# A change to a kernel

A Trainium2 kernel in Tile. Each change is traced through the code before it is run; then its result is given, and at the end why.

## The inputs

From the reference program:

~~~python
D_MODEL = 1024
BATCH = 1
SEQ = 256
DEPTH = 4
GRID_W = 64
CTX_LEN = 256
N_MIXERS = 3
N_A = (DEPTH + 2) // 3
N_B = (DEPTH + 1) // 3
N_C = DEPTH // 3
NORM_EPS = 1e-6
ROPE_BASE = 10000.0
Q_BLOCK = 128
NEG_INF = -1e30
MOD_GAIN = 0.5
A_HEADS = 8
A_Q_RANK = 512
A_KV_RANK = 256
A_NOPE = 128
A_ROPE = 64
A_VDIM = 128
A_WIDTH = A_HEADS * A_VDIM
A_IN = A_Q_RANK + A_KV_RANK + A_ROPE + A_WIDTH
B_HEADS = 16
B_KV_HEADS = 4
B_GROUP = B_HEADS // B_KV_HEADS
B_HDIM = 64
B_WINDOW = 128
B_BLOCK = 128
B_WIDTH = B_HEADS * B_HDIM
B_KVW = B_KV_HEADS * B_HDIM
B_IN = B_WIDTH + 2 * B_KVW + B_WIDTH
C_WIDTH = D_MODEL
C_ORDER = 2
C_SHORT = 3
C_BANDS = 16
C_EMB = 1 + 2 * C_BANDS
C_FFN = 64
C_TARGET = 1e-2
C_FAST = 0.3
C_SLOW = 1.5
C_MIN_DECAY = math.log(C_TARGET) / C_SLOW
C_MAX_DECAY = math.log(C_TARGET) / C_FAST
C_FILTER_GAIN = 0.1
C_IN = (C_ORDER + 1) * C_WIDTH + C_WIDTH
DEPTH_2 = 1
CHUNK = 64
D_POOL = D_MODEL // 2
POOL_WINDOWS = (2, 4, 8, 16)
D_MLSTM = D_MODEL // 2
def setup_inputs(seed=0):
    out = dict(first_inputs(seed))
    for name, value in second_inputs(seed + 1).items():
        if name != "x":
            out[name + "_2"] = value
    return out
def setup_inputs(seed=0):
    import zlib
    import numpy as np
    out = dict(_drawn_inputs(seed))
    spreads = {}
    factors = {'g_pre': 4.435,
     'g_post': 3.992,
     'a_g_q': 8.0,
     'a_g_kv': 3.86,
     'b_sink': 8.0,
     'c_conv_b': 3.661,
     'c_f_freq': 8.0,
     'b_rg_2': 15.549,
     'b_re_2': 41.656,
     'g_head_2': 4.256,
     'pool_scale_2': 3.17}
    for name, (base, spread) in spreads.items():
        noise = np.random.default_rng([zlib.crc32(name.encode()), seed]).standard_normal(out[name].shape)
        drawn = base * np.exp(spread * noise) if base else spread * noise
        out[name] = __import__('jax').numpy.asarray(drawn.astype(out[name].dtype))
    for name, factor in factors.items():
        out[name] = (out[name] * factor).astype(out[name].dtype)
    return out
~~~

## The kernel

This version passes the check below. Parts that the changes do not touch are left out, as marked.

~~~python
import math
from contextlib import ExitStack
import numpy as np
import concourse.bass as bass
import concourse.tile as tile
from concourse import mybir
from concourse._compat import with_exitstack
F32 = mybir.dt.float32
F32R = mybir.dt.float32r
BF16 = mybir.dt.bfloat16
I32 = mybir.dt.int32
AF = mybir.ActivationFunctionType
# ... lines 13 to 16 left out
P = 128
# ... lines 18 to 23 left out
_C_SIZES = [
    ("ident", 128), ("ropec", 128), ("ropes", 128), ("causal", 128),
# ... lines 26 to 35 left out
def _constants():
# ... lines 37 to 42 left out
    put("ident", np.eye(P))
# ... lines 44 to 81 left out
    zt[:33] = z.T
    deltas = np.abs(np.linspace(MIN_DECAY, MAX_DECAY, 1024, dtype=f32))
    dec = np.exp((-t * deltas).astype(f32).astype(np.float64)).astype(f32)
    dec = dec.reshape(P, 2, 1024)
    return {
        "k_const": c,
        "k_dft": np.ascontiguousarray(dft),
# ... lines 89 to 94 stand in the diff
        E = stack.enter_context
        self.pers = E(tc.tile_pool(name="pers", bufs=1))
        self.sm = E(tc.tile_pool(name="sm", bufs=4))
        self.ps = E(tc.tile_pool(name="ps", bufs=1, space=PSUM))
        self.dram = E(tc.tile_pool(name="dram", bufs=1, space=DRAM))
        self.q = []
        self.pop = 0
        self.due = 0
    def open_a(self, stack):
        tc = self.tc
        E = stack.enter_context
        self.big = E(tc.tile_pool(name="big", bufs=25))
        self.rawp = E(tc.tile_pool(name="rawp", bufs=3))
        self.wp = E(tc.tile_pool(name="wp", bufs=10))
        self.tmp = E(tc.tile_pool(name="tmp", bufs=1))
    def acc(self):
        return self.ps.tile([P, 512], F32, tag="acc", bufs=4, name="acc")
    def tp(self):
        return self.ps.tile([P, 512], F32, tag="tp", bufs=2, name="tp")
    def oo(self):
        return self.ps.tile([P, 512], F32, tag="oo", bufs=2, name="oo")
    def t2(self, dt=F32):
        return self.tmp.tile([P, 512], dt, tag="t2", bufs=6, name="t2")
    def t4(self, dt=F32):
        return self.tmp.tile([P, 1024], dt, tag="t4", bufs=3, name="t4")
    def small(self, n=8, tag="sm"):
        return self.sm.tile([P, 8], F32, tag=tag, name=tag)[:, 0:n]
    def bigrows(self, n, dt=F32, width=512):
        per = 1024 // width
        tiles = [self.big.tile([P, 1024], dt, tag="S4", name="S4") for _ in range((n + per - 1) // per)]
        return _Rows(tiles, per, width)
    def bg(self, n=1):
        for _ in range(n):
            if self.q:
                self.q.pop(0)()
    def tick(self):
        if self.due >= 1:
            self.due -= 1
            self.bg()
# ... lines 134 to 136 left out
    def setup(self):
        nc, A = self.nc, self.A
# ... lines 139 to 153 left out
        self.ident = self.const("ident")
        self.cols = self.pers.tile([P, 3, P], F32, name="cols")
        self.colsf = self.cols.rearrange("p a b -> p (a b)")
        def turn(b):
            ps = self.tp()
            nc.tensor.transpose(ps[:, 0:P], rows[:, b, :], self.ident)
            nc.vector.tensor_copy(self.cols[:, b, :], ps[:, 0:P])
        turn(2)
# ... lines 162 to 165 left out
        th = self.sm.tile([P, 16], F32, tag="cth", bufs=1, name="cth")
        nc.scalar.activation(th, cc, AF.Tanh, scale=0.5)
# ... lines 168 to 175 left out
        for s in range(2):
            for t in range(2):
                self.resid.append(self.pers.tile([P, 1024], F32, name=f"res{t}") if s
                                  else self.bigrows(1, F32, 1024).at(0))
        def rest():
# ... lines 181 to 189 left out
            turn(0)
            turn(1)
# ... lines 192 to 196 left out
            nc.scalar.activation(self.identr, self.ident, AF.Copy)
            self.selr = self.pers.tile([P, 2, P], F32R, name="selr")
            nc.scalar.activation(self.selr.rearrange("p a b -> p (a b)"), c2[:, 256:512], AF.Copy)
# ... lines 200 to 202 left out
            nc.vector.tensor_copy(self.identb, self.ident)
# ... lines 204 to 214 left out
    def split(self, hi, lo, src):
        self.nc.scalar.activation(hi, src, AF.Copy)
        self.nc.vector.tensor_tensor(lo, src, hi.bitcast(F32), op=ALU.subtract)
    def wchunk(self, apf, kt, n, scales=None):
# ... lines 219 to 221 left out
        for k0 in range(0, kt, kp):
            m = min(kp, kt - k0)
            raw = self.rawp.tile([P, 1024], F32, tag="raw", name="raw")[:, 0:m * n]
            hi = self.wp.tile([P, 1024], F32R, tag="w4", name="w4")[:, 0:m * n]
            lo = self.wp.tile([P, 1024], F32R, tag="w4", name="w4")[:, 0:m * n]
            self.due += self.pop
            src = apf(k0, m)
            dst = raw.rearrange("p (k n) -> p k n", k=m)
            if len(src.shape) == 4:
                dst = dst.rearrange("p k (h c) -> p k h c", h=src.shape[2])
                for q in range(m):
                    nc.sync.dma_start(dst[:, q], src[:, q])
            else:
                nc.sync.dma_start(dst, src)
            if scales is None:
                self.split(hi, lo, raw)
            else:
                for q in range(m):
                    sl = slice(q * n, (q + 1) * n)
                    sc = scales(k0 + q)
                    nc.scalar.activation(hi[:, sl], raw[:, sl], AF.Copy, scale=sc)
                    nc.vector.scalar_tensor_tensor(lo[:, sl], raw[:, sl], sc, hi[:, sl].bitcast(F32),
                                                   op0=ALU.mult, op1=ALU.subtract)
            for q in range(m):
                out.append((hi[:, q * n:(q + 1) * n], lo[:, q * n:(q + 1) * n]))
        return out
    def wcols(self, ap2, c0, n, kt, scales=None):
        return self.wchunk(
            lambda k0, m: ap2[k0 * P:(k0 + m) * P, c0:c0 + n].rearrange("(k p) n -> p k n", p=P), kt, n, scales)
    def mm3(self, ps, lh, ll, rh, rl, start, stop):
        mm = self.nc.tensor.matmul
        mm(ps, lh, rh, start=start, stop=False)
        mm(ps, lh, rl, start=False, stop=False)
        mm(ps, ll, rh, start=False, stop=stop)
    def projT(self, w, act, tiles, evac, n=512, view=None):
        kt = len(w)
        v = view or (lambda a: a)
        for i in range(0, len(tiles), 2):
            pair = tiles[i:i + 2]
            accs = {}
            for k0 in range(0, kt, 4):
                self.tick()
                for t in pair:
                    if k0 == 0:
                        accs[t] = self.acc()
                    for k in range(k0, min(kt, k0 + 4)):
# ... lines 268 to 270 left out
                    if k0 + 4 >= kt:
                        evac(t, accs.pop(t))
    def tileF(self, w, act, f, cols, ps, pick=None):
# ... lines 274 to 281 left out
    def projF(self, w, act, c0, c1, nf, evac, split=False):
        cols = [(c0, c1)] if not split else [(c0, (c0 + c1) // 2), ((c0 + c1) // 2, c1)]
        if split:
            accs = [self.acc() for _ in range(nf)]
# ... lines 286 to 302 left out
    def sumsq(self, src, ss):
        self.nc.scalar.activation(self.junk[:, 0:src.free_size()], src, AF.Square, accum_out=ss)
    def mods(self, l):
        nc, A = self.nc, self.A
        m = {
            "mt": self.sm.tile([P, 2, 2, 8], F32, tag="mt", bufs=2, name="mt"),
            "G": self.sm.tile([P, 2, 8], F32, tag="mG", bufs=2, name="mG"),
        }
        def load(st, ci):
            c0 = ci * 256
            st["raw"] = []
            for kh in range(2):
                raw = self.rawp.tile([P, 1024], F32, tag="rawm", bufs=2, name="rawm").rearrange("p (k n) -> p k n", k=4)
                nc.sync.dma_start(raw, A["w_mod"][l][kh * 512:(kh + 1) * 512, c0:c0 + 256]
                                  .rearrange("(k p) n -> p k n", p=P))
                st["raw"].append(raw)
            if ci >= 8:
# ... lines 320 to 322 left out
                st["g"] = g[:, 0:256], g[:, 256:512]
# ... lines 324 to 326 left out
        def multiply(st, ci):
            ps = self.oo()[:, 0:256]
            for kh in range(2):
                for g in range(4):
                    nc.tensor.matmul(ps[32 * g:32 * g + 32], self.cond[:, 4 * kh + g, :], st["raw"][kh][:, g, :],
                                     start=kh == 0, stop=kh == 1)
            if ci < 8:
                st["ev"] = self.t2()[:, 0:256]
                nc.any.tensor_copy(st["ev"], ps)
            else:
                hl = self.t2(F32R)
                st["ev"] = hl[:, 0:256], hl[:, 256:512]
                self.split(*st["ev"], ps)
        def place(st, ci):
            ev = st["ev"]
            if ci < 8:
                tp = self.tp()[:, 0:256]
                for f in range(2):
                    nc.tensor.transpose(tp[:, f * P:(f + 1) * P], ev[:, f * P:(f + 1) * P], self.ident)
                kind, k0 = 1 - ci // 4, ci % 4 * 2
                for r in range(2):
                    o = m["mt"][:, kind, r, k0:k0 + 2]
                    nc.vector.tensor_reduce(
                        o, tp.rearrange("p (f g j) -> p f g j", f=2, g=4)[:, :, :, r], axis=AX.X, op=ALU.add)
# ... lines 351 to 356 left out
            else:
                gp, bb = st["g"]
                b = self.oo()
# ... lines 360 to 367 left out
        def item(ci):
            st = {}
            return [lambda: load(st, ci), lambda: multiply(st, ci), lambda: place(st, ci)]
# ... lines 371 to 373 left out
    def tr_split(self, src, s, nk, hi, lo, mod=None):
        nc = self.nc
        c = slice(s * 256, s * 256 + 256)
        for kp in range(0, nk, 2):
            ps = self.tp()
            for kk in range(2):
                for t in range(2):
                    nc.tensor.transpose(ps[:, kk * 256 + t * P:kk * 256 + (t + 1) * P],
                                        src[t][:, (kp + kk) * P:(kp + kk + 1) * P], self.ident)
# ... lines 383 to 386 left out
            else:
# ... lines 388 to 390 left out
                for kk in range(2):
                    k = kp + kk
                    nc.scalar.activation(t3[:, kk], ps3[:, kk], AF.Identity, scale=G[:, k:k + 1],
                                         bias=0.0 if Sh is None else Sh[:, k:k + 1])
                nc.any.tensor_copy(h, t3)
                nc.vector.tensor_tensor(l, t3, h.bitcast(F32), op=ALU.subtract)
# ... lines 397 to 479 left out
    def softmax(self, S, n, scale, head=None):
# ... lines 481 to 490 left out
        nc.scalar.activation(p, S, AF.Exp, scale=scale, bias=nm, accum_out=sm)
# ... lines 492 to 499 left out
    def pT(self, p2, nk):
        nc = self.nc
        PT = self.t4().rearrange("p (k n) -> p k n", k=4)
# ... lines 503 to 511 left out
        nc.scalar.activation(th, ps, AF.Tanh, scale=0.5)
        nc.vector.scalar_tensor_tensor(dst, th, 1.0, ps, op0=ALU.add, op1=ALU.mult)
    def mla(self, l, j, hh, hl, nxt):
        nc, A = self.nc, self.A
# ... lines 516 to 518 left out
        tiles = [0, 1, 2, 3] if full else [2, 3]
        q0 = 0 if full else 256
        scale = 192.0 ** -0.5
# ... lines 522 to 576 left out
        for hg in range(0, 8, 2):
# ... lines 578 to 587 left out
            for hx in range(2):
                h = hg + hx
                for s in streams:
# ... lines 591 to 599 left out
                    PT = self.pT(p2, n // P)
# ... lines 601 to 607 left out
        for half in range(2):
# ... lines 609 to 614 left out
    def swa(self, l, hh, hl, m):
        nc, A = self.nc, self.A
        act = lambda k: (hh.at(k), hl.at(k))
        w_in = A["b_w_in"][0]
        tiles = [0, 1, 2, 3]
        gate = [None, None]
        scale = 64.0 ** -0.5
# ... lines 622 to 654 left out
        for hp in range(8):
            if hp % 2 == 0:
                wg = self.wcols(w_in, 1536 + 128 * hp, 256, 8)
# ... lines 658 to 693 left out
        for half in range(2):
# ... lines 695 to 699 left out
    def load_dft(self):
        nc = self.nc
        raw = self.t4()
# ... lines 703 to 711 left out
        nc.vector.tensor_scalar(a, ps, b, freq, op0=ALU.add, op1=ALU.mult)
# ... lines 713 to 720 left out
    def filters(self):
        nc, A = self.nc, self.A
# ... lines 723 to 731 left out
        ps = self.tp()
# ... lines 733 to 735 left out
        ps = self.tp()
# ... lines 737 to 744 left out
        def part(o, u):
# ... lines 746 to 792 left out
            def item(d):
                st = {}
# ... lines 795 to 797 left out
    def hyena(self, l, hh, hl, m):
        nc, A = self.nc, self.A
# ... lines 800 to 803 left out
        def conv_short(ps, f):
# ... lines 805 to 811 left out
            tp = self.tp()
            uv = u.rearrange("p (s j par) -> p par s j", s=2, par=2)
            for par in range(2):
                for s in range(2):
                    q = 2 * par + s
                    nc.tensor.transpose(tp[:, q * P:(q + 1) * P], uv[:, par, s], self.ident)
            return tp.rearrange("p (q c) -> p q c", q=4)
        four = lambda a: a.rearrange("p (q c) -> p q c", q=4)
        S4 = lambda dt=F32: self.bigrows(1, dt, 1024).at(0)
        wload = lambda j, u: self.wcols(A["c_w_in"][0], j * 1024 + 256 * u, 256, 8)
        both = [(0, 512)]
        def proj(w, j, u, fl, dst, cols=both):
# ... lines 824 to 826 left out
            sl = slice(fl * P, fl * P + P)
# ... lines 828 to 831 left out
        def dft(o, u, z):
            K = S4()
# ... lines 834 to 836 left out
            for d in range(2):
                sp = []
                for par in range(2):
                    ps = self.acc()
                    q = slice(par * 512, par * 512 + 512)
                    self.mm3(ps, dh[:, 2 * d + par], dl[:, 2 * d + par], z[0][:, q], z[1][:, q], True, True)
                    sp.append(ps)
                x = self.t4()
                e = self.t2()
                nc.scalar.activation(e, sp[0], AF.Copy)
                nc.vector.tensor_tensor(x[:, 0:512], e, sp[1], op=ALU.add)
                a, b = (e, sp[1]) if d == 0 else (sp[1], e)
                nc.vector.tensor_tensor(x[:, 512:1024], a, b, op=ALU.subtract)
                X.append(x)
            def prod(eng, out, x, kind):
                for q in range(2):
                    h = slice(q * 512, (q + 1) * 512)
# ... lines 854 to 856 left out
            Ys, Y2 = S4(), S4()
# ... lines 858 to 860 left out
            nc.vector.tensor_tensor(Y2, X[0], Y2, op=ALU.subtract)
# ... lines 862 to 864 left out
            for d, Y in ((0, Y2), (1, Ys)):
                for par in range(2):
                    op = ALU.add if (d == 0) == (par == 0) else ALU.subtract
                    t = self.t2()
                    nc.vector.tensor_tensor(t, Y[:, 0:512], Y[:, 512:1024], op=op)
                    hl_ = S4(F32R)
                    h_, l_ = hl_[:, 0:512], hl_[:, 512:1024]
                    self.split(h_, l_, t)
                    ab.append((h_, l_))
            return ab
        def inv(ab):
            y = [self.oo() for _ in range(2)]
# ... lines 877 to 883 left out
        z = (S4(F32R), S4(F32R))
        wg = wload(3, 0)
        gate = self.bigrows(2)
        accs = [self.acc() for _ in range(4)]
        for s in range(2):
            for i in range(4):
                self.tileF((wz, wg)[i // 2], act, i % 2, [(s * 256, s * 256 + 256)], accs[i][:, s * 256:s * 256 + 256])
        for f in range(2):
            t = conv_short(accs[f], f)
            sl = slice(f * P, f * P + P)
            self.split(four(z[0])[:, :, sl], four(z[1])[:, :, sl], t)
            self.gate2(gate.at(f), accs[2 + f])
        for u in range(4):
            if u:
                wg = wload(3, u)
                gate = self.bigrows(2)
                for f in range(2):
                    ps = self.acc()
                    self.tileF(wg, act, f, both, ps)
# ... lines 903 to 905 left out
            gx0 = S4()
# ... lines 907 to 909 left out
            z1 = (S4(F32R), S4(F32R))
            for par in range(2):
                sl = slice(par * 512, par * 512 + 512)
# ... lines 913 to 916 left out
            gx1 = S4()
# ... lines 918 to 920 left out
            if u < 3:
                wz = wload(0, u + 1)
                z = (S4(F32R), S4(F32R))
# ... lines 924 to 927 left out
            z2 = self.t4()
            for par in range(2):
                sl = slice(par * 512, par * 512 + 512)
                nc.vector.tensor_tensor(z2[:, sl], y[par], gx1[:, sl], op=ALU.mult)
            for f in range(2):
                tp = self.tp()
                for q in range(4):
                    nc.tensor.transpose(tp[:, q * P:(q + 1) * P], four(z2)[:, q, f * P:(f + 1) * P], self.ident)
                gv = gate.at(f).rearrange("p (s j par) -> p par s j", s=2, par=2)
                for par in range(2):
                    nc.vector.scalar_tensor_tensor(
                        gv[:, par], tp[:, par * 256:par * 256 + 256].rearrange("p (s j) -> p s j", s=2), 0.5,
                        gv[:, par], op0=ALU.mult, op1=ALU.mult)
            gates.append(gate)
        for half in range(2):
            oh, ol = self.bigrows(4, F32R), self.bigrows(4, F32R)
            for i in range(2):
                self.split(oh.pair(2 * i), ol.pair(2 * i), gates[2 * half + i].pair(0))
            ohl.append((oh, ol))
        self.outproj(A["c_w_out"][0], ohl, [0, 1, 2, 3], m)
    def hybrid(self):
        nc, A = self.nc, self.A
# ... lines 950 to 953 left out
        T2 = [0, 1]
# ... lines 955 to 961 left out
        bif = self.sm.tile([64, 1], F32, tag="bif", bufs=1, name="bif")
        for i in range(2):
            nc.gpsimd.dma_start(bif[32 * i:32 * i + 4], A["b_if_2"][0:1, 4 * i:4 * i + 4].rearrange("a b -> b a"))
        pif = self.oo()[0:64, 0:256]
# ... lines 966 to 992 left out
        nc.vector.scalar_tensor_tensor(a[:, 128:384], f, 0.0, e, op0=ALU.min, op1=ALU.subtract)
        F = scan(a, ALU.add)
        nc.vector.tensor_tensor(gf[0:4], ig, F, op=ALU.subtract)
# ... lines 996 to 1003 left out
        tpg = self.tp()
        for t in T2:
            nc.tensor.transpose(tpg[:, t * 64:t * 64 + 64], gf[:, t * P:(t + 1) * P], self.ident[0:64, 0:64])
        gT = self.sm.tile([P, 2, 64], F32, tag="gT", bufs=1, name="gT")
        nc.vector.tensor_copy(gT.rearrange("p a b -> p (a b)"), tpg[:, 0:128])
        en = self.sm.tile([P, 2, 4], F32, tag="en", bufs=1, name="en")
        nc.scalar.activation(en, gT[:, :, 32:36], AF.Exp, scale=-1.0)
        qk = []
        for i, nm in enumerate(("conv_q", "conv_k")):
            rows = self.bigrows(4, F32, 256)
            qk.append(rows)
            def ev(fi, ps, rows=rows, nm=nm):
                u = ps[:, 0:256]
                y = self.t2()[:, 0:256]
                nc.scalar.activation(y, u, AF.Copy, scale=self.colap(nm, 12 + fi))
# ... lines 1019 to 1026 left out
        va = [self.bigrows(1, F32, 1024).at(0)[:, 0:528].rearrange("p (h c) -> p h c", h=4) for _ in T2]
        for t in T2:
            nc.gpsimd.memset(va[t][:, :, 128:129], 1.0)
        w = self.wcols(w_in, 1536, 512, 8)
        self.projT(w, act, T2, lambda t, ps: nc.any.tensor_copy(va[t][:, :, 0:128], ps.rearrange("p (h c) -> p h c", h=4)))
        hm2 = self.bigrows(2)
        hm = [hm2.at(t) for t in T2]
        nq = self.sm.tile([P, 2, 4], F32, tag="nq", bufs=1, name="nq")
# ... lines 1035 to 1037 left out
        for hp in range(0, 4, 2):
            num = [self.oo() for _ in T2]
            for hx in range(2):
                h = hp + hx
                nb = self.tp()[:, 0:256]
                nc.tensor.matmul(nb, self.ident[0:4, h:h + 1].broadcast_to([4, P]), nM, start=True, stop=True)
                ws = []
                for si in T2:
# ... lines 1046 to 1056 left out
                    ws.append(wt)
                sl = slice(hx * 129, hx * 129 + 129)
# ... lines 1059 to 1061 left out
            for t in T2:
# ... lines 1063 to 1077 left out
        def ev_u(g, ps):
            wnd = 2 << g
            bufs = []
            for _ in range(2):
                b = self.t2()[:, 0:272]
                nc.gpsimd.memset(b[:, 0:16], 0.0)
                bufs.append(b)
            nc.vector.tensor_copy(bufs[0][:, 16:272], ps[:, 0:256])
            a, b = bufs
# ... lines 1087 to 1092 left out
            nc.vector.scalar_tensor_tensor(dd, a[:, 16:272], 1.0 / wnd, ps[:, 0:256], op0=ALU.mult, op1=ALU.subtract)
            ic = self.const("invcnt")[:, g * 16:g * 16 + wnd - 1]
            nc.vector.tensor_tensor(dd[:, 0:wnd - 1], a[:, 16:15 + wnd], ic, op=ALU.mult)
            nc.vector.tensor_tensor(dd[:, 0:wnd - 1], dd[:, 0:wnd - 1], ps[:, 0:wnd - 1], op=ALU.subtract)
            yp = self.tp()[:, 0:256]
            nc.tensor.matmul(yp, wpl[:, g], dd, start=True, stop=True)
            sc = self.colap("pool_scale", g)
            nc.scalar.activation(ypr[0].at(g), yp, AF.Copy, scale=sc)
            nc.vector.scalar_tensor_tensor(ypr[1].at(g), yp, sc, ypr[0].at(g).bitcast(F32), op0=ALU.mult, op1=ALU.subtract)
# ... lines 1102 to 1107 left out
        so = [so2.at(t) for t in T2]
        def ev_o(t, ps):
            nc.scalar.activation(so[t], ps, AF.Tanh, scale=0.5)
            nc.vector.scalar_tensor_tensor(so[t], so[t], 1.0, ghb, op0=ALU.add, op1=ALU.mult)
        w = self.wcols(w_in, 2048, 512, 8)
        self.projT(w, act, T2, ev_o)
        for t in T2:
            mv = self.sm.tile([P, 4, 2], F32, tag="mv", bufs=2, name="mv")
            for h in range(4):
                st = self.small(6, "bn")
                nc.vector.bn_stats(st, hm[t][:, h * P:(h + 1) * P])
                nc.vector.bn_aggr(mv[:, h], st)
            v = self.small(4, "ln_v")
            nc.vector.tensor_scalar(v, mv[:, :, 1], EPS, None, op0=ALU.add)
            r = self.small(4, "ln_r")
            nc.gpsimd.tensor_tensor(r, v, self.nhalf[:, 0:4], op=ALU.pow)
            for h in range(4):
                x = hm[t][:, h * P:(h + 1) * P]
                nc.vector.tensor_scalar(x, x, mv[:, h, 0:1], r[:, h:h + 1], op0=ALU.subtract, op1=ALU.mult)
# ... lines 1127 to 1132 stand in the diff
            for i, (c0, wb, br) in enumerate(((2568, "w_br_a_2", ypr), (3592, "w_br_b_2", hmr))):
                th = {}
                def ev_g(t, ps):
                    th[t] = self.t2()
                    nc.scalar.activation(th[t], ps, AF.Tanh, scale=0.5)
                def ev_y(t, ps):
                    if i == 0:
                        nc.vector.scalar_tensor_tensor(mg[t][:, sl], th[t], 1.0, ps, op0=ALU.add, op1=ALU.mult)
                    else:
                        nc.vector.scalar_tensor_tensor(th[t], th[t], 1.0, ps, op0=ALU.add, op1=ALU.mult)
                        nc.vector.tensor_tensor(mg[t][:, sl], mg[t][:, sl], th[t], op=ALU.add)
                w = self.wcols(w_in, c0 + half * 512, 512, 8)
# ... lines 1145 to 1150 stand in the diff
        nc.sync.dma_start(self.wr[:, 0:8, 0:4], A["w_rg_2"][0].rearrange("(k p) c -> p k c", p=P))
        nc.sync.dma_start(self.wr[:, 0:8, 4:36], A["w_re_2"][0].rearrange("(k p) c -> p k c", p=P))
        nc.gpsimd.dma_start(self.wr[:, 8, 0:4], A["b_rg_2"].broadcast_to([P, 4]))
        nc.gpsimd.dma_start(self.wr[:, 8, 4:36], A["b_re_2"].broadcast_to([P, 32]))
        mr = (self.bigrows(8, F32R, 256), self.bigrows(8, F32R, 256))
        self.tr_split(mg, 0, 8, *mr)
        self.ss = [self.small(2, "hy_ss") for _ in T2]
        self.h2 = [self.t4() for _ in T2]
        h2T = self.bigrows(8, F32, 256)
        self.logits = [self.oo()[:, 0:36] for _ in T2]
        for half in range(2):
            sl = slice(half * 512, half * 512 + 512)
            def ev_m(t, ps):
# ... lines 1164 to 1166 left out
                self.sumsq(res[t][:, sl], self.ss[t][:, half:half + 1])
                tp = self.tp()
                for k in range(4):
                    nc.tensor.transpose(tp[:, k * P:(k + 1) * P], a[:, k * P:(k + 1) * P], self.ident)
                dst = h2T.tiles[half].rearrange("p (k n) -> p k n", k=4)[:, :, t * P:(t + 1) * P]
                nc.any.tensor_copy(dst, tp.rearrange("p (k n) -> p k n", k=4))
                for k in range(4 * half, 4 * half + 4):
                    nc.tensor.matmul(self.logits[t], h2T.at(k)[:, t * P:(t + 1) * P], self.wr[:, k],
                                     start=k == 0, stop=k == 7)
            w = self.wcols(A["w_out_2"][0], half * 512, 512, 8)
            self.projT(w, lambda k: (mr[0].at(k), mr[1].at(k)), T2, ev_m)
    def first_max(self, src, n, oh):
        nc = self.nc
        mx = self.sm.tile([P, 2], F32, tag="fm_m", bufs=4, name="fm_m")
        nc.vector.tensor_reduce(mx, src, axis=AX.X, op=ALU.max)
        eq = self.sm.tile([P, 2, 8], F32, tag="fm_e", bufs=2, name="fm_e")[:, :, 0:n]
        nc.vector.tensor_tensor(eq, src, mx.unsqueeze(2).broadcast_to([P, 2, n]), op=ALU.is_ge)
        io = bc(self.const("iota")[:, 0:n], 2)
        nc.vector.scalar_tensor_tensor(eq, eq, -64.0, io, op0=ALU.mult, op1=ALU.add)
        ix = self.sm.tile([P, 2], F32, tag="fm_i", bufs=4, name="fm_i")
# ... lines 1187 to 1216 stand in the diff
            nc.vector.tensor_tensor(r2[:, t:t + 1], self.ss[t][:, 0:1], self.ss[t][:, 1:2], op=ALU.add)
        r = self.rstd(r2, 1024, 2)
        lg = one("lg", 2, 36)
        for t in T2:
            nc.vector.scalar_tensor_tensor(lg[:, t], self.logits[t], r[:, t:t + 1], self.wr[:, 8],
                                           op0=ALU.mult, op1=ALU.add)
        hx = []
        for t in T2:
# ... lines 1225 to 1230 stand in the diff
        og = ohg.unsqueeze(3).broadcast_to(sh4)
        gmax = self.first_max(lg[:, :, 0:4], 4, ohg)
        eg = one("eg", 2, 4)
        nc.vector.tensor_tensor(eg, lg[:, :, 0:4], gmax.unsqueeze(2).broadcast_to([P, 2, 4]), op=ALU.subtract)
        nc.scalar.activation(eg, eg, AF.Exp)
        pg = one("pg", 2)
# ... lines 1237 to 1239 left out
        Am = self.sm.tile([P, 2, 32], BF16, tag="Am", bufs=1, name="Am")
# ... lines 1241 to 1247 left out
        nc.vector.tensor_tensor(e2, m2, m1, op=ALU.subtract)
# ... lines 1249 to 1251 left out
        nc.vector.tensor_tensor(by(Am), a8.unsqueeze(2).broadcast_to(sh4), og, op=ALU.mult)
# ... lines 1253 to 1257 left out
        for t in T2:
            hi, lo = hx[t]
            nc.vector.scalar_tensor_tensor(lo, self.h2[t], r[:, t:t + 1], hi.bitcast(F32), op0=ALU.mult, op1=ALU.subtract)
        ps = self.tp()
# ... lines 1262 to 1272 left out
        nc.vector.tensor_tensor(by(W), w8.unsqueeze(2).broadcast_to(sh4), og, op=ALU.mult)
# ... lines 1274 to 1278 left out
        flag = self.sm.tile([P, 1], I32, tag="flag", bufs=1, name="flag")
# ... lines 1280 to 1282 left out
        yacc = [[self.acc() for _ in range(2)] for _ in T2]
        iot = bc(self.const("iota"), 4)
        def group(grp):
            es = slice(4 * grp, 4 * grp + 4)
            Pm = []
            for t in T2:
                p = self.t2(F32R).rearrange("p (e u s) -> p e u s", e=4, u=2)
                for u in range(2):
# ... lines 1291 to 1298 stand in the diff
                    c = slice((kp + kk) * P, (kp + kk + 1) * P)
                    for i, t in enumerate(T2):
                        for part in range(2):
                            nc.tensor.matmul(ps[:, kk * 256:kk * 256 + 256], hx[t][part][:, c],
                                             Pm[t][:, :, 0],
# ... lines 1304 to 1310 stand in the diff
                    for t in T2:
                        nc.tensor.transpose(ps[:, e * 256 + t * P:e * 256 + (t + 1) * P].bitcast(F32R),
                                            dup(t, ep + e), self.identr)
                nc.any.tensor_copy(PT[:, ep:ep + 2], ps.rearrange("p (e n) -> p e n", e=2))
            ps = self.tp()
            for e in range(4):
                for t in T2:
                    nc.tensor.matmul(ps[:, e:e + 1], dup(t, e).bitcast(F32), W[:, t, 4 * grp + e:4 * grp + e + 1],
                                     start=t == 0, stop=t == 1)
            sw = self.small(4, "sw")
# ... lines 1321 to 1381 stand in the diff
            ss = self.small(4, "fi_ss")
            for hf in range(2):
                for t in T2:
                    x = res[t][:, hf * 512:hf * 512 + 512]
                    if add:
                        nc.vector.tensor_tensor(x, x, yacc[t][hf], op=ALU.add)
                    self.sumsq(x, ss[:, 2 * t + hf:2 * t + hf + 1])
# ... lines 1389 to 1392 left out
            for t in T2:
                y = self.t4()
# ... lines 1395 to 1398 left out
        with tc.If(rv > 0):
            h2T = self.bigrows(8, F32, 256)
            for t in T2:
                a = self.t4()
                nc.vector.tensor_tensor(a, hx[t][0].bitcast(F32), hx[t][1].bitcast(F32), op=ALU.add)
                for kp in range(0, 8, 4):
                    ps = self.tp()
                    for kk in range(4):
                        nc.tensor.transpose(ps[:, kk * P:(kk + 1) * P], a[:, (kp + kk) * P:(kp + kk + 1) * P], self.ident)
                    for kk in range(4):
                        nc.vector.tensor_copy(h2T.at(kp + kk)[:, t * P:(t + 1) * P], ps[:, kk * P:(kk + 1) * P])
            with tc.For_i(0, 32, 1) as e:
                wc = self.sm.tile([P, 2], F32, tag="wc", bufs=2, name="wc")
                nc.sync.dma_start(wc, wov_d[:, :, bass.ds(e, 1)].rearrange("p t o -> p (t o)"))
                ld = lambda src, k0, n: src[bass.ds(e, 1), k0 * P:(k0 + n) * P, :].rearrange("o (k p) n -> p (o k) n", p=P)
                g, u, d = [], [], []
                for i in range(4):
                    for lst, src in ((g, wg_), (u, wu_)):
                        s = S4().rearrange("p (k n) -> p k n", k=2)
                        nc.sync.dma_start(s, ld(src, 2 * i, 2))
                        lst += [s[:, 0], s[:, 1]]
                for i in range(4):
                    s = S4().rearrange("p (k n) -> p k n", k=1)
                    nc.sync.dma_start(s, ld(wd_, i, 1))
                    d.append(s[:, 0])
                for t in T2:
                    pg_, pu_ = self.acc(), self.acc()
                    for k in range(8):
                        lx = h2T.at(k)[:, t * P:(t + 1) * P]
                        nc.tensor.matmul(pg_, lx, g[k], start=k == 0, stop=k == 7)
                        nc.tensor.matmul(pu_, lx, u[k], start=k == 0, stop=k == 7)
                    sg = self.t2()
                    nc.scalar.activation(sg, pg_, AF.Silu)
                    nc.vector.tensor_tensor(sg, sg, pu_, op=ALU.mult)
                    ps = self.tp()
                    for k in range(4):
                        nc.tensor.transpose(ps[:, k * P:(k + 1) * P], sg[:, k * P:(k + 1) * P], self.ident)
                    hT = self.t2()
                    nc.vector.tensor_copy(hT, ps)
                    for hf in range(2):
                        dn = self.oo()
                        for k in range(4):
                            nc.tensor.matmul(dn, hT[:, k * P:(k + 1) * P], d[k][:, hf * 512:hf * 512 + 512],
                                             start=k == 0, stop=k == 3)
                        x = res[t][:, hf * 512:hf * 512 + 512]
                        nc.vector.scalar_tensor_tensor(x, dn, wc[:, t:t + 1], x, op0=ALU.mult, op1=ALU.add)
            final(False)
    def run(self, out):
# ... lines 1447 to 1454 left out
        for l in range(4):
# ... lines 1456 to 1462 left out
            self.pop, self.due = 1, 0
# ... lines 1464 to 1472 left out
def skewed(items):
    n = max(len(i) for i in items)
    def turn(j):
        for s in range(n - 1, -1, -1):
            if 0 <= j - s < len(items):
                items[j - s][s]()
    return [lambda j=j: turn(j) for j in range(len(items) + n - 1)]
class _Rows:
    def __init__(self, tiles, per, width):
        self.tiles, self.per, self.width = tiles, per, width
    def at(self, r):
        o = r % self.per * self.width
        return self.tiles[r // self.per][:, o:o + self.width]
    def pair(self, r):
        o = r % self.per
        return self.tiles[r // self.per].rearrange("p (k n) -> p k n", n=self.width)[:, o:o + 2]
# ... lines 1489 to 1497 left out
_INS = [
# ... lines 1499 to 1502 left out
    "w_re_2", "b_re_2", "w_e_gate_2", "w_e_up_2", "w_e_down_2", "g_final_2",
]
_OUTS = [((1, 256, 1024), "float32")]
def kernel(**inputs):
# ... lines 1507 to 1510 left out
    for name, a in [(n, inputs[n]) for n in _INS] + list(_constants().items()):
        a = np.ascontiguousarray(a)
        arrays[f"in_{name}_dram"] = a
        names.append(name)
        args.append(nc.dram_tensor(f"in_{name}_dram", a.shape, mybir.dt.from_np(a.dtype), kind="ExternalInput").ap())
    outs = []
    for i, (shape, dtype) in enumerate(_OUTS):
        dt = mybir.dt.from_np(np.dtype(dtype))
        outs.append(nc.dram_tensor(f"out_{i}_dram", shape, dt, kind="ExternalOutput").ap())
# ... lines 1520 to 1523 left out
~~~

## The check

Each version is built for the chip and then run in the instruction-level simulator with its race detector on. The run must end, and the outputs must be finite and agree with the reference within bounds. A version can fail by a data race, a semaphore race, a deadlock, NaN or inf, wrong values, a read of memory that it has not written, or a refusal by the build. The simulator fills memory that was never written with NaN and refuses most reads of bytes that still belong to an earlier tile. Tile gives a tile its slot at its first write; tiles of one tag take their slots in the order in which the code first writes them, while other ready work may be reordered; a deadlock over slots is found when the kernel is built.

## Change 1, to the kernel above

~~~diff
--- before.py
+++ after.py
@@ -89,6 +89,7 @@
         "k_z": zt,
         "k_dec": np.ascontiguousarray(dec),
     }
+EXPERT_TAGS = ["S4"] * 10 + ["rawm"] * 2 + ["S4"] * 8 + ["raw"] * 3 + ["w4"] * 10 + ["S4"] * 2
 class _Builder:
     def __init__(self, tc, A, stack):
         self.tc, self.nc, self.A = tc, tc.nc, A
@@ -1127,6 +1128,8 @@
             nc.vector.scalar_tensor_tensor(hm[t], hm[t], 0.5, so[t], op0=ALU.mult, op1=ALU.mult)
         hmr = (self.bigrows(4, F32R, 256), self.bigrows(4, F32R, 256))
         self.tr_split(hm, 0, 4, *hmr)
+        self.xw = []
+        self.q += [lambda: self.more_experts(1)] * 12 + [lambda: self.more_experts(2)] * 4
         mg = [self.t4() for _ in T2]
         for half in range(2):
             sl = slice(half * 512, half * 512 + 512)
@@ -1145,6 +1148,7 @@
                 self.projT(w, act, T2, ev_g)
                 w = self.wcols(A[wb][0], half * 512, 512, 4)
                 self.projT(w, lambda k: (br[0].at(k), br[1].at(k)), T2, ev_y)
+        self.bg(max(0, len(self.q) - 4))
         gf = self.bigrows(1, F32, 1024).at(0)
         nc.gpsimd.dma_start(gf, A["g_ffn_2"].broadcast_to([P, 1024]))
         self.wr = self.t2()[:, 0:324].rearrange("p (k c) -> p k c", k=9)
@@ -1187,30 +1191,28 @@
         nc.vector.tensor_reduce(ix, eq, axis=AX.X, op=ALU.min)
         nc.vector.tensor_tensor(oh, eq, ix.unsqueeze(2).broadcast_to([P, 2, n]), op=ALU.is_equal)
         return mx
+    def more_experts(self, n):
+        for _ in range(n):
+            p = len(self.xw)
+            if p == 32 * 12:
+                return
+            tag = EXPERT_TAGS[p % len(EXPERT_TAGS)]
+            pool, bufs = {"S4": (self.big, 25), "w4": (self.wp, 10), "raw": (self.rawp, 3), "rawm": (self.rawp, 2)}[tag]
+            a = pool.tile([P, 1024], F32, tag=tag, bufs=bufs, name=tag)
+            e, i = divmod(p, 12)
+            if i < 8:
+                src = self.A[("w_e_gate_2", "w_e_up_2")[i % 2]][0, e, (i // 2) * 256:(i // 2) * 256 + 256, :]
+                self.nc.sync.dma_start(a.rearrange("p (k n) -> p k n", k=2), src.rearrange("(k p) n -> p k n", p=P))
+            else:
+                self.nc.sync.dma_start(a, self.A["w_e_down_2"][0, e, (i - 8) * P:(i - 7) * P, :])
+            self.xw.append(a)
     def moe(self, out):
         nc, A, tc = self.nc, self.A, self.tc
         T2 = [0, 1]
         res = self.resid[2:4]
         S4 = lambda dt=F32: self.bigrows(1, dt, 1024).at(0)
         wg_, wu_, wd_ = (A[n][0] for n in ("w_e_gate_2", "w_e_up_2", "w_e_down_2"))
-        def pieces(e):
-            g, u, d = [], [], []
-            spots = [S4() for _ in range(6)]
-            spots += [self.wp.tile([P, 1024], F32, tag="w4", name="w4") for _ in range(4)]
-            spots.append(self.rawp.tile([P, 1024], F32, tag="raw", name="raw"))
-            spots.append(self.rawp.tile([P, 1024], F32, tag="rawm", bufs=2, name="rawm"))
-            at = lambda src, k0, n: src[e, k0 * P:(k0 + n) * P, :].rearrange("(k p) n -> p k n", p=P)
-            for i in range(4):
-                for lst, src, o in ((g, wg_, 0), (u, wu_, 4)):
-                    s = spots[o + i].rearrange("p (k n) -> p k n", k=2)
-                    nc.sync.dma_start(s, at(src, 2 * i, 2))
-                    lst += [s[:, 0], s[:, 1]]
-            for i in range(4):
-                s = spots[8 + i]
-                nc.sync.dma_start(s, wd_[e, i * P:(i + 1) * P, :])
-                d.append(s)
-            return g, u, d
-        ready = [pieces(0), pieces(1)]
+        self.more_experts(33 - len(self.xw))
         one = lambda tag, *sh: self.sm.tile([P, *sh], F32, tag=tag, bufs=1, name=tag)
         r2 = one("r2", 2)
         for t in T2:
@@ -1225,6 +1227,7 @@
             hi, lo = S4(F32R), S4(F32R)
             nc.scalar.activation(hi, self.h2[t], AF.Copy, scale=r[:, t:t + 1])
             hx.append((hi, lo))
+        self.more_experts(2)
         sh4 = [P, 2, 4, 8]
         by = lambda a: a.rearrange("p t (g e) -> p t g e", g=4)
         ohg = one("ohg", 2, 4)
@@ -1291,8 +1294,7 @@
                     nc.vector.tensor_tensor(p[:, :, u], pos[:, t, es].unsqueeze(2).broadcast_to([P, 4, 64]), iot,
                                             op=ALU.is_equal)
                 Pm.append(p)
-            spot = lambda dt: self.t4(dt) if grp % 2 == 0 else S4(dt)
-            xg = _Rows([spot(F32), spot(F32)], 4, 256)
+            xg = _Rows([self.t4(), self.t4()], 4, 256)
             for kp in range(0, 8, 2):
                 ps = self.tp()
                 for kk in range(2):
@@ -1304,7 +1306,7 @@
                                              start=i == 0 and part == 0, stop=i == 1 and part == 1)
                 nc.any.tensor_copy(xg.pair(kp), ps.rearrange("p (k n) -> p k n", k=2))
             dup = lambda t, e: Pm[t][:, e].rearrange("p u s -> p (u s)")
-            PT = spot(F32R).rearrange("p (e n) -> p e n", e=4)
+            PT = (S4 if grp % 2 else self.t4)(F32R).rearrange("p (e n) -> p e n", e=4)
             for ep in range(0, 4, 2):
                 ps = self.tp()
                 for e in range(2):
@@ -1321,61 +1323,59 @@
             nc.vector.tensor_copy(sw, ps[:, 0:4])
             return xg, PT, sw
         def up(ge):
-            grp, e = ge // 4, ge % 4
-            st = live[ge] = {"g": groups[grp], "d": ready[ge][2]}
-            xg = groups[grp][0]
-            wg, wu, _ = ready[ge]
+            xg, PT, sw = groups[ge // 4]
+            e = ge % 4
+            w = self.xw[12 * ge:12 * ge + 12]
             gu = self.oo()
             for k in range(8):
+                if k in (0, 2, 4) and live:
+                    live[0][0]()
+                    del live[0][0]
+                    if not live[0]:
+                        del live[0]
                 lx = xg.at(k)[:, e * 64:e * 64 + 64]
-                nc.tensor.matmul(gu[0:64], lx, wg[k], start=k == 0, stop=k == 7)
-                nc.tensor.matmul(gu[64:128], lx, wu[k], start=k == 0, stop=k == 7)
+                for half in range(2):
+                    nc.tensor.matmul(gu[64 * half:64 * half + 64], lx, w[k // 2 * 2 + half][:, k % 2 * 512:k % 2 * 512 + 512],
+                                     start=k == 0, stop=k == 7)
             sg = self.t2()
             nc.scalar.activation(sg[0:64], gu[0:64], AF.Silu)
             nc.vector.tensor_tensor(sg[0:64], sg[0:64], gu[64:128], op=ALU.mult)
-            st["sg"] = sg
-        def down(ge):
-            st = live[ge]
-            sg, wd, sw, e = st["sg"], st["d"], st["g"][2], ge % 4
-            ps = self.tp()
-            for k in range(4):
-                nc.tensor.transpose(ps[:, k * 64:k * 64 + 64], sg[0:64, k * P:(k + 1) * P], self.ident[0:64, 0:64])
-            hT = self.t2()[:, 0:256]
-            nc.vector.tensor_copy(hT, ps[:, 0:256])
-            dn = self.oo()
-            for k in range(4):
+            st = {}
+            def turn():
+                ps = self.tp()
+                for k in range(4):
+                    nc.tensor.transpose(ps[:, k * 64:k * 64 + 64], sg[0:64, k * P:(k + 1) * P], self.ident[0:64, 0:64])
+                st["h"] = self.t2()[:, 0:256]
+                nc.vector.tensor_copy(st["h"], ps[:, 0:256])
+            def down():
+                dn = self.oo()
+                for k in range(4):
+                    for hf in range(2):
+                        nc.tensor.matmul(dn[64 * hf:64 * hf + 64], st["h"][:, k * 64:k * 64 + 64],
+                                         w[8 + k][:, hf * 512:hf * 512 + 512], start=k == 0, stop=k == 3)
+                st["yb"] = []
                 for hf in range(2):
-                    nc.tensor.matmul(dn[64 * hf:64 * hf + 64], hT[:, k * 64:k * 64 + 64],
-                                     wd[k][:, hf * 512:hf * 512 + 512], start=k == 0, stop=k == 3)
-            st["yb"] = []
-            for hf in range(2):
-                yb = self.t2(F32R)
-                a = slice(64 * hf, 64 * hf + 64)
-                b = slice(64 - 64 * hf, 128 - 64 * hf)
-                nc.scalar.activation(yb[a], dn[a], AF.Copy, scale=sw[a, e:e + 1])
-                nc.vector.scalar_tensor_tensor(yb[b], dn[a], sw[a, e:e + 1], yb[a].bitcast(F32),
-                                               op0=ALU.mult, op1=ALU.subtract)
-                st["yb"].append(yb)
-        def scatter(ge):
-            st = live.pop(ge)
-            PT = st["g"][1]
-            for hf in range(2):
-                for t in T2:
-                    nc.tensor.matmul(yacc[t][hf], PT[:, ge % 4, t * P:(t + 1) * P], st["yb"][hf],
-                                     start=ge == 0, stop=ge == 31)
-        groups, live = [group(0)], {}
-        ready.append(pieces(2))
-        for ge in range(34):
-            if ge < 32:
-                up(ge)
-                if ge + 3 < 32:
-                    ready.append(pieces(ge + 3))
-                if ge % 4 == 2 and ge < 28:
-                    groups.append(group(ge // 4 + 1))
-            if 1 <= ge <= 32:
-                down(ge - 1)
-            if ge >= 2:
-                scatter(ge - 2)
+                    yb = self.t2(F32R)
+                    a = slice(64 * hf, 64 * hf + 64)
+                    b = slice(64 - 64 * hf, 128 - 64 * hf)
+                    nc.scalar.activation(yb[a], dn[a], AF.Copy, scale=sw[a, e:e + 1])
+                    nc.vector.scalar_tensor_tensor(yb[b], dn[a], sw[a, e:e + 1], yb[a].bitcast(F32),
+                                                   op0=ALU.mult, op1=ALU.subtract)
+                    st["yb"].append(yb)
+            def scatter():
+                for hf in range(2):
+                    for t in T2:
+                        nc.tensor.matmul(yacc[t][hf], PT[:, e, t * P:(t + 1) * P], st["yb"][hf],
+                                         start=ge == 0, stop=ge == 31)
+            return [turn, down, scatter]
+        groups, live = [group(0)], []
+        for ge in range(32):
+            live.append(up(ge))
+            if ge % 4 == 3 and ge < 31:
+                groups.append(group(ge // 4 + 1))
+            self.more_experts(12)
+        for f in live[0]:
+            f()
         gl = S4()
         nc.gpsimd.dma_start(gl, A["g_final_2"].rearrange("(a n) -> a n", a=1).broadcast_to([P, 1024]))
         def final(add):
~~~

### Trace

1. Hunks in diff order.
   - `EXPERT_TAGS`: 10 S4, 2 rawm, 8 S4, 3 raw, 10 w4, 2 S4. That is 35 entries, 20 of them S4.
   - Hybrid: 16 closures go on `self.q` (12 load one piece, 4 load two), and a `bg` drain down to 4 follows the merge loop.
   - `more_experts`: one DMA per piece into a tile of the cyclic tag. `pieces`/`ready` go.
   - `moe` start: the list is filled to 33 pieces, with 2 more after `hi`.
   - `group`: `xg` always in t4, `PT` in S4 for odd groups.
   - `up/down/scatter`: now three closures run inside the next `up` at k = 0, 2, 4. The driver loop is rewritten.

2. Does a piece hold what `up` reads? For i < 8, the source is gate or up by `i % 2`, rows `(i // 2) * 256` onward, viewed as `p k n` with k=2, n=512. `up` reads `w[k // 2 * 2 + half][:, k % 2 * 512:...]`.
   - k=0, half 0: w[0], columns 0..511, gate rows 0..127.
   - k=5, half 1: w[5], columns 512..1023. Piece 5 is up with chunk 2, rows 512..767, second half rows 640..767, which is contraction block 5.
   - k=7, half 1: w[7], up rows 896..1023.
   - Down: piece 8+k holds rows k*128, read as `w[8 + k]`.

   All agree. Gate lands in gu[0:64] and up in gu[64:128], as SiLU and the multiply expect.

3. Is the list long enough at `self.xw[12 * ge:12 * ge + 12]`? Before ge=0 it has 35 pieces, and each trip adds 12. At ge=15 it has 35+180=215 and needs 192. At ge=28 it has 371 and needs 348. At ge=29 the count stops at 384 through `p == 32 * 12`. At ge=31 it needs 384. Every slice is full.

4. Closure order. At ge=0 `live` is empty, so nothing runs, and then its list is appended. At ge=1: k=0 runs turn(0), k=2 down(0), k=4 scatter(0). The inner list empties and `del live[0]` removes it before `live.append`. At ge=31 the closures of 30 run, and `for f in live[0]` finishes 31. `sg`, `w`, `e`, `PT`, `sw` and `ge` are locals of each `up` call, so late binding does no harm. Scatter goes 0..31 with `start=ge == 0`, `stop=ge == 31`, so the yacc groups open and close once.

5. PSUM. Could the interleaving break an open accumulation? While gu is open for k=0..7, PE writes tp (turn), dn (oo) and yacc (acc), all separate tiles in separate banks. The Trainium skill's PSUM page confines a `first_mm` clear to one bank and the quadrants written. The gu halves occupy quadrants 0-1 and 2-3, so their two starts stay apart too. The dn halves do likewise.

   Slots of oo: the first-write order is gu0, gu1, dn0, gu2, dn1. gu2 needs gu1 or dn0 gone. gu1 is consumed by `sg` at the end of up(1), dn0 by the yb pair within up(1). Both readers precede gu2 in code. dn1 takes the other slot. Two buffers suffice. The four acc slots stay with yacc, and logits in oo are read into `lg` earlier.

6. t4, three buffers. h2 takes two and dies at the `lo` computation. group(0) takes xg (2) and PT0 (1). group(1) comes after up(3), so xg0 has had all its readers. PT0 still waits for scatter(3) in up(4), so xg1 plus PT0 make three. group(2) follows up(7): xg1 is dead and PT0 went in up(4), so xg2 plus PT2 make three. The pattern repeats with period two. An even PT always meets an odd group whose PT is in S4.

7. t2, six buffers. At `group`: sg (1) plus Pm (2). Inside `up`: old sg, h, two yb, new sg, five at most. `wr` is last read at `lg`, before group(0). No shortage.

8. S4 in the hybrid, 25 buffers. Is there room for 18 early S4 pieces? Ticks in the merge loop: per branch an 8-tile projection gives 2 and a 4-tile one gives 1. Two branches and two halves give 12. `due` grows by one per chunk when `pop` is 1 (4+2 per branch), enough for 3 ticks. So the 12 single loads run there, and if fewer ran, the `bg` line finishes them. They use 10 S4 and both rawm; rawm otherwise belongs to `mods`.

   Live beside them: ypr 2, hmr 2, and act as hi/lo of 8 rows of 256, 4 tiles if built like `mr`. That is 8+10=18. The line that builds `act` is left out.

9. The output projection then holds gf 1, mr 4, h2T 2, plus 10 pieces: 17. Its four ticks (two per half) add 8 S4: 25 exactly. Code order: gf, mr, pieces 12..15, h2T tile 0, pieces 16..19, h2T tile 1. The last takes slot 25, with none waiting on a later release. Could the double loads run too early, beside act? That needs more than 12 pops before the drain. The printed ticks are exactly 12 and the drain leaves 4. The left-out lines at 1164 could hold another S4 tile, but `a` is sliced at 512 columns, t2 width; this remains unseen.

10. `moe` start. `more_experts(33 - len)` covers positions 20..32, three raw and ten w4, whose hybrid readers are all earlier in code. If the ticks had not fired, the missing S4 pieces would load here, with mr, gf and h2T already at their last readers. Then hi0, hi1, pieces 33 and 34, lo0, lo1: 18+2+2+2=24 S4.

11. Steady state. After up(0), pieces 35..46 replace 0..11 in the same tags. Those replacing 8..11 wait at most for `down(0)`, coded in `up(1)`. Does down(0) need any DMA queued behind them? It follows gu matmuls on pieces 12..15, and up(1) as a whole reads 12..23, all issued before 35. No cycle.

    At group(1) the list reaches 71. Pieces below 36 are finished, piece 35 by down(2) in up(3). The S4 among 36..70 number 20, hx holds 4, PT1 is the 25th. It fits. Pieces 71..82 then follow 36..47, the last four of those by down(3) in up(4), which reads 48..59, already issued. PT1 goes with scatter(7) in up(8), well before PT3 after up(11). Any 35 consecutive pieces also hold 2 rawm, 3 raw and 10 w4, each equal to its bufs. `gl` and the conditional block come after every piece has its last reader.

12. Space and operands. No tag grows and the tile size is 1024 fp32 throughout. The DMA views match shapes [128,2,512] and [128,1024]. The loads are plain copies on sync, and Tile supplies each tile's waits.

13. Weighing. The riskiest access is h2T's second tile, and PT in odd groups, each taking the 25th S4 slot. The counts 1+4+2+18 and 20+4+1 close them, provided no left-out line holds another S4 tile. Values, PSUM groups and order hold. The forecast is a pass, with a slot deadlock as the main residual risk.

Verdict before the run: it passes the check (chance of passing: 86 in 100).

### Result

The version passed the check.

## Why change 1 passed

A near version deadlocked:

~~~text
DeadlockException: Deadlock detected!
Tile tp_15799 (needed by I-15800, InstMatmult from kernel.py::1320) is waiting for a slot of tag 'tp' (without tag= or offset=, a tile's tag is its name) of pool 'ps' (bufs=2); all of that tag's slots are held by tp_15787, tp_15793.
[cut]
~~~

From that version to this one:

~~~diff
--- before.py
+++ after.py
@@ -1372,7 +1372,7 @@
         for ge in range(32):
             live.append(up(ge))
-            self.more_experts(12)
             if ge % 4 == 3 and ge < 31:
                 groups.append(group(ge // 4 + 1))
+            self.more_experts(12)
         for f in live[0]:
             f()
~~~

The easiest place to break is S4 (`bufs=25`) where an odd group takes `PT` as `(S4 if grp % 2 else self.t4)(F32R)`. Here `self.more_experts(12)` stands after `groups.append(...)`. So at `ge` 3 the list holds 35+36=71 pieces, and the live window 36..70 has 20 S4 pieces. With 4 `hx` tiles, `PT` is the 25th.

The near version loads 71..82 first. Ten of these are S4 (71..79 and 82). Slots come from 36..43 (8, finished by `up(3)`) and the one free slot: 9. Piece 82 must wait for a reader inside `up(4)`, written after `group(1)`: `down` of expert 3 for 44 or 47, the gu matmuls for 48..54. `PT`, first written after 82 in code order, waits behind it. Until then the two `tp` tiles whose copies write `PT` stay held, and the third `tp`, the one for the `sw` matmul, gets no slot.

The message fits: an `InstMatmult` waits for `tp`, `bufs=2`, both slots held. Counted on from the hunk headers of change 1, line 1320 is the `sw` matmul in `group`, the next user of `tp` after the two tiles copied into `PT`. The message does not name S4 or the group; the count makes `group(7)` the first call that cannot go on. The rule comes from the check's text: tiles of one tag are first written in code order. The deadlock arises at build, so nothing reaches a chip.

The trace in hindsight. The forecast was right. Step 11 gave the ground: 71 pieces at `group(1)`, 20 S4 plus 4 plus `PT` making 25, and pieces 71..82 issued only afterwards, with the same window of 35 pieces at each later odd group, `group(7)` included. The near run shows the cost of the other order. One detail of step 11 is false: `down(0)` is called at k = 2 of `up(1)`, before the matmuls of that k, so it follows gu matmuls on pieces 12 and 13 only, not 12..15. The step's conclusion stands, because those pieces too are issued before 35. Steps 8 and 9 rest on left-out lines: how `act` is built, the chunk size behind the `due` count, and lines in `ev_m` that might hold another S4 tile. The pass settles that no slot deadlock follows from them at 25 buffers; it does not show each count separately.

To carry over. When prefetch loads share a ring of slots with a working tile, count the slots at that tile's first write, and check that no load written before it in code waits on a reader written after it.
